# SSD scan: folding the decayed state term into the diagonal term's PSUM accumulation, with a per-head scaled C operand

A Trainium2 kernel in raw Bass, reviewed for correctness before it was run.

## The reference

~~~python
import jax, jax.numpy as jnp
from jax import lax
import numpy as np
D_MODEL = 1024
BATCH = 1
SEQ = 512
DEPTH = 2
CHUNK = 64
N_MIXERS = 2
EPS = 1e-6
SSD_EXPAND = 2
SSD_D_INNER = SSD_EXPAND * D_MODEL
SSD_HEAD_DIM = 64
SSD_N_HEADS = SSD_D_INNER // SSD_HEAD_DIM
SSD_N_GROUPS = 8
SSD_HEADS_PER_GROUP = SSD_N_HEADS // SSD_N_GROUPS
SSD_D_STATE = 128
SSD_CONV_W = 4
SSD_BC_DIM = SSD_N_GROUPS * SSD_D_STATE
SSD_CONV_DIM = SSD_D_INNER + 2 * SSD_BC_DIM
SSD_IN_DIM = SSD_D_INNER + SSD_CONV_DIM + SSD_N_HEADS
SC_WIDTH = D_MODEL
SC_CONV_W = 3
FFN_HIDDEN = 2816
FFN_CONV_W = 3
N_SSD_LAYERS = (DEPTH + 1) // 2
N_SC_LAYERS = DEPTH // 2
kernel_name = "hybrid_ssd_shortconv_convffn_sandwich"
def rms_norm(x, g):
    xf = x.astype(jnp.float32)
    y = xf * lax.rsqrt(jnp.mean(xf * xf, axis=-1, keepdims=True) + EPS)
    return (y * g.astype(jnp.float32)).astype(x.dtype)
def causal_dwconv(x, w, b=None):
    k = w.shape[0]
    length = x.shape[1]
    xp = jnp.pad(x, ((0, 0), (k - 1, 0), (0, 0)))
    out = xp[:, 0:length] * w[0]
    for t in range(1, k):
        out = out + xp[:, t:t + length] * w[t]
    if b is not None:
        out = out + b
    return out
def ssd_scan(x, dt, a_head, b_in, c_in):
    bsz, length, h, p = x.shape
    g, n = b_in.shape[2], b_in.shape[3]
    r = h // g
    nc = length // CHUNK
    xf = (x.astype(jnp.float32) * dt[..., None]).reshape(bsz, nc, CHUNK, g, r, p)
    a = (dt * a_head).reshape(bsz, nc, CHUNK, g, r)
    a = jnp.moveaxis(a, 2, -1)
    a_cs = jnp.cumsum(a, axis=-1)
    bc = b_in.astype(jnp.float32).reshape(bsz, nc, CHUNK, g, n)
    cc = c_in.astype(jnp.float32).reshape(bsz, nc, CHUNK, g, n)
    seg = a_cs[..., :, None] - a_cs[..., None, :]
    tri = jnp.tril(jnp.ones((CHUNK, CHUNK), dtype=bool))
    lmat = jnp.exp(jnp.where(tri, seg, -jnp.inf))
    cb = jnp.einsum("bclgn,bcsgn->bcgls", cc, bc)
    y_diag = jnp.einsum("bcgls,bcgrls,bcsgrp->bclgrp", cb, lmat, xf)
    decay_states = jnp.exp(a_cs[..., -1:] - a_cs)
    states = jnp.einsum("bclgn,bcgrl,bclgrp->bcgrpn", bc, decay_states, xf)
    chunk_decay = jnp.exp(a_cs[..., -1])
    def step(s, inp):
        st, dec = inp
        return s * dec[..., None, None] + st, s
    init = jnp.zeros((bsz, g, r, p, n), jnp.float32)
    _, prev = lax.scan(step, init, (jnp.moveaxis(states, 1, 0), jnp.moveaxis(chunk_decay, 1, 0)))
    prev = jnp.moveaxis(prev, 0, 1)
    y_off = jnp.einsum("bclgn,bcgrpn,bcgrl->bclgrp", cc, prev, jnp.exp(a_cs))
    return (y_diag + y_off).reshape(bsz, length, h, p)
def ssd_mixer(h, w_in, conv_w, conv_b, dt_bias, a_log, d_skip, norm_w, w_out):
    bsz, length, _ = h.shape
    zxbcdt = h @ w_in
    z = zxbcdt[..., :SSD_D_INNER]
    xbc = zxbcdt[..., SSD_D_INNER:SSD_D_INNER + SSD_CONV_DIM]
    dt_raw = zxbcdt[..., SSD_D_INNER + SSD_CONV_DIM:]
    xbc = jax.nn.silu(causal_dwconv(xbc, conv_w, conv_b))
    xs = xbc[..., :SSD_D_INNER].reshape(bsz, length, SSD_N_HEADS, SSD_HEAD_DIM)
    bs = xbc[..., SSD_D_INNER:SSD_D_INNER + SSD_BC_DIM].reshape(bsz, length, SSD_N_GROUPS, SSD_D_STATE)
    cs = xbc[..., SSD_D_INNER + SSD_BC_DIM:].reshape(bsz, length, SSD_N_GROUPS, SSD_D_STATE)
    dt = jax.nn.softplus(dt_raw.astype(jnp.float32) + dt_bias.astype(jnp.float32))
    a_head = -jnp.exp(a_log.astype(jnp.float32))
    y = ssd_scan(xs, dt, a_head, bs, cs)
    y = y + xs.astype(jnp.float32) * d_skip.astype(jnp.float32)[:, None]
    y = y.reshape(bsz, length, SSD_D_INNER).astype(h.dtype)
    y = rms_norm(y * jax.nn.silu(z), norm_w)
    return y @ w_out
def shortconv_mixer(h, w_in, conv_w, w_out):
    bcv = h @ w_in
    gb = bcv[..., :SC_WIDTH]
    gc = bcv[..., SC_WIDTH:2 * SC_WIDTH]
    v = bcv[..., 2 * SC_WIDTH:]
    u = causal_dwconv(gc * v, conv_w)
    return (gb * u) @ w_out
def conv_ffn(h, w_up, conv_w, conv_b, w_down):
    up = h @ w_up
    gate = causal_dwconv(up[..., :FFN_HIDDEN], conv_w, conv_b)
    val = up[..., FFN_HIDDEN:]
    return (jax.nn.silu(gate) * val) @ w_down
def setup_inputs(seed: int = 0) -> dict:
    key = jax.random.key(seed)
    ks = jax.random.split(key, 20)
    f32 = jnp.float32
    nrm = lambda k, shape, s: jax.random.normal(k, shape, f32) * s
    x = jax.random.normal(ks[0], (BATCH, SEQ, D_MODEL), f32)
    gains = lambda k: 1.0 + nrm(k, (DEPTH, D_MODEL), 0.02)
    dt0 = jnp.exp(jax.random.uniform(ks[8], (N_SSD_LAYERS, SSD_N_HEADS), f32,
                                     np.float32(np.log(1e-3)), np.float32(np.log(1e-1))))
    return {
        "x": x,
        "mix_pre_g": gains(ks[1]),
        "mix_post_g": gains(ks[2]),
        "ffn_pre_g": gains(ks[3]),
        "ffn_post_g": gains(ks[4]),
        "ssd_w_in": nrm(ks[5], (N_SSD_LAYERS, D_MODEL, SSD_IN_DIM), D_MODEL ** -0.5),
        "ssd_conv_w": nrm(ks[6], (N_SSD_LAYERS, SSD_CONV_W, SSD_CONV_DIM), SSD_CONV_W ** -0.5),
        "ssd_conv_b": nrm(ks[7], (N_SSD_LAYERS, SSD_CONV_DIM), 0.01),
        "ssd_dt_bias": dt0 + jnp.log(-jnp.expm1(-dt0)),
        "ssd_A_log": jnp.log(jax.random.uniform(ks[9], (N_SSD_LAYERS, SSD_N_HEADS), f32, 1.0, 16.0)),
        "ssd_D": 1.0 + nrm(ks[10], (N_SSD_LAYERS, SSD_N_HEADS), 0.1),
        "ssd_norm_w": 1.0 + nrm(ks[11], (N_SSD_LAYERS, SSD_D_INNER), 0.02),
        "ssd_w_out": nrm(ks[12], (N_SSD_LAYERS, SSD_D_INNER, D_MODEL), SSD_D_INNER ** -0.5),
        "sc_w_in": nrm(ks[13], (N_SC_LAYERS, D_MODEL, 3 * SC_WIDTH), D_MODEL ** -0.5),
        "sc_conv_w": nrm(ks[14], (N_SC_LAYERS, SC_CONV_W, SC_WIDTH), SC_CONV_W ** -0.5),
        "sc_w_out": nrm(ks[15], (N_SC_LAYERS, SC_WIDTH, D_MODEL), SC_WIDTH ** -0.5),
        "ffn_w_up": nrm(ks[16], (DEPTH, D_MODEL, 2 * FFN_HIDDEN), D_MODEL ** -0.5),
        "ffn_conv_w": nrm(ks[17], (DEPTH, FFN_CONV_W, FFN_HIDDEN), FFN_CONV_W ** -0.5),
        "ffn_conv_b": nrm(ks[18], (DEPTH, FFN_HIDDEN), 0.01),
        "ffn_w_down": nrm(ks[19], (DEPTH, FFN_HIDDEN, D_MODEL), FFN_HIDDEN ** -0.5),
    }
def reference(x, mix_pre_g, mix_post_g, ffn_pre_g, ffn_post_g,
              ssd_w_in, ssd_conv_w, ssd_conv_b, ssd_dt_bias, ssd_A_log, ssd_D,
              ssd_norm_w, ssd_w_out, sc_w_in, sc_conv_w, sc_w_out,
              ffn_w_up, ffn_conv_w, ffn_conv_b, ffn_w_down):
    for i in range(DEPTH):
        j = i // N_MIXERS
        h = rms_norm(x, mix_pre_g[i])
        if i % N_MIXERS == 0:
            m = ssd_mixer(h, ssd_w_in[j], ssd_conv_w[j], ssd_conv_b[j], ssd_dt_bias[j],
                          ssd_A_log[j], ssd_D[j], ssd_norm_w[j], ssd_w_out[j])
        else:
            m = shortconv_mixer(h, sc_w_in[j], sc_conv_w[j], sc_w_out[j])
        x = x + rms_norm(m, mix_post_g[i])
        f = conv_ffn(rms_norm(x, ffn_pre_g[i]), ffn_w_up[i], ffn_conv_w[i], ffn_conv_b[i], ffn_w_down[i])
        x = x + rms_norm(f, ffn_post_g[i])
    return x
_drawn_inputs = setup_inputs
def setup_inputs(seed=0):
    import zlib
    import numpy as np
    out = dict(_drawn_inputs(seed))
    spreads = {}
    factors = {'ffn_post_g': 3.155, 'ssd_conv_b': 3.454, 'ffn_conv_b': 6.286}
    for name, (base, spread) in spreads.items():
        noise = np.random.default_rng([zlib.crc32(name.encode()), seed]).standard_normal(out[name].shape)
        drawn = base * np.exp(spread * noise) if base else spread * noise
        out[name] = __import__('jax').numpy.asarray(drawn.astype(out[name].dtype))
    for name, factor in factors.items():
        out[name] = (out[name] * factor).astype(out[name].dtype)
    return out
~~~

## The kernel before

This version passed the check below.

Parts that the change does not touch are left out, as marked.

~~~python
from contextlib import ExitStack
import concourse.bass as bass
from concourse import mybir
F32 = mybir.dt.float32
F32R = mybir.dt.float32r
ALU = mybir.AluOpType
ACT = mybir.ActivationFunctionType
P = 128
EPS = 1e-6
KT = 8
def build(nc, x, mix_pre_g, mix_post_g, ffn_pre_g, ffn_post_g, ssd_w_in, ssd_conv_w, ssd_conv_b,
          ssd_dt_bias, ssd_A_log, ssd_D, ssd_norm_w, ssd_w_out, sc_w_in, sc_conv_w, sc_w_out,
          ffn_w_up, ffn_conv_w, ffn_conv_b, ffn_w_down, out):
    _, T, D = x.shape
    C = T // P
    DT = D // P
    DEPTH = mix_pre_g.shape[0]
    INNER = ssd_norm_w.shape[1]
    IT = INNER // P
    HEADS = ssd_D.shape[1]
    GROUPS = 8
    HG = HEADS // GROUPS
    XG = IT // GROUPS
    HX = HG // XG
    HD = P // HX
    STATE = P
    SSD_CW = ssd_conv_w.shape[1]
    CONV_T = ssd_conv_w.shape[2] // P
    W = sc_conv_w.shape[2]
    WT = W // P
    HIDDEN = ffn_conv_b.shape[1]
    FT = HIDDEN // P
    CW = ffn_conv_w.shape[1]
    LATER = T - P
    EXPS = 3 + XG * HX
    HALF_D = D // 2
    assert (T, D, C, DT, DEPTH, IT, FT, HD, CW, SSD_CW) == (512, 1024, 4, 8, 2, 16, 22, 64, 3, 4)
    def col_ssd_w(tap, t):
        return 0, tap * CONV_T + t
    def col_ssd_b(t):
        return 1, t
    GAINS = CONV_T
    def col_gain(which, layer, k):
        return 1, GAINS + which * DEPTH * DT + layer * DT + k
    NORM_W = GAINS + 2 * DEPTH * DT
    MIX_PRE, FFN_PRE = range(2)
    def col_norm_w(t):
        return 1, NORM_W + t
    def col_ffn_w(layer, tap, t):
        return 2 + layer, tap * FT + t
# ... lines 51 to 54 left out
    PAGES = {
# ... lines 56 to 63 left out
    ROWS = {n: max(at + s.shape[0] for at, s in page) for n, page in PAGES.items()}
    N_PAGE1 = len(PAGES[1])
    N_PARAM = sum(len(page) for page in PAGES.values())
# ... lines 67 to 69 left out
    AT_X, AT_B = INNER, 2 * INNER
    AT_C = AT_B + GROUPS * STATE
    AT_DT = AT_C + GROUPS * STATE
    def tall(src, at):
        return src[:, :, at:at + P], "p (k n) -> p k n"
    def flat(src, k):
        return src[k * P:(k + 1) * P, :], None
    SOURCES = []
# ... lines 78 to 81 left out
    U_OUT = len(SOURCES)
    SOURCES += [flat(ssd_w_out[0], k) for k in range(IT)]
    U_UP, U_DOWN = [0, 0], [0, 0]
    for layer in range(DEPTH):
        if layer == 1:
            U_SC = len(SOURCES)
            SOURCES += [tall(w_sc, part * W + i * P) for i in range(WT) for part in (1, 2, 0)]
            U_SCO = len(SOURCES)
# ... lines 90 to 94 left out
    U_END = len(SOURCES)
    GU = 6
    SLOTS = 5
# ... lines 98 to 108 left out
    LAST = 4
# ... lines 110 to 115 left out
    UP_BANKS = [(6, 7, 0, 1), (0, 1, 2, 3)]
    SC_BANKS = (2, 3, 4, 5, 6, 7)
    AHEAD = 3
    acs_dram = nc.dram_tensor("acs_dram", [HEADS, T], F32, kind="Internal").ap()
    ctx = ExitStack()
    with ctx:
        def sb(name, shape, dt=F32, stack=ctx):
            return stack.enter_context(nc.sbuf_tensor(name, shape, dt))
        def sem(name):
            return ctx.enter_context(nc.semaphore(name))
        bank = [ctx.enter_context(nc.psum_tensor(f"bank{n}", [P, 512], F32)) for n in range(8)]
# ... lines 127 to 132 left out
        par = sb("par", [P, 4, P])
        eps, unread = sb("eps", [P, 1]), sb("unread", [P, 1 + DEPTH])
        sums, rest_sum, q_tok = sb("sums", [P, 4, 2 * C]), sb("rest_sum", [P, 4, C]), sb("q_tok", [P, C])
        root, r_post = sb("root", [P, 4, C]), sb("r_post", [P, 4, C])
        x_sums, r_pre_tok = sb("x_sums", [P, 3, C]), sb("r_pre_tok", [P, 3, C])
        with ExitStack() as ssd:
            acs_b = sb("acs_b", [P, HG, T], stack=ssd)
            mask = sb("mask", [P, HG, T], stack=ssd)
            feat = sb("feat", [P, 4, T], stack=ssd)
            pad = sb("pad", [P, 2, SSD_CW - 1 + T], stack=ssd)
            cbm = sb("cbm", [P, T], stack=ssd)
            b_tok = sb("b_tok", [P, LATER], stack=ssd)
            xdt = sb("xdt", [P, C, HG * HD], stack=ssd)
            xdd = sb("xdd", [P, C - 1, HG * HD], stack=ssd)
            prev = sb("prev", [P, C - 1, HG * HD], stack=ssd)
            e_row = sb("e_row", [P, XG, LATER], stack=ssd)
            z_act = sb("z_act", [P, XG, T], stack=ssd)
            square, total = sb("square", [P, 2, T], stack=ssd), sb("total", [P, T], stack=ssd)
            decay, c_decay = sb("decay", [P, HG, C - 1], stack=ssd), sb("c_decay", [P, HG, C - 1], stack=ssd)
            acs_tok, dt_tok = sb("acs_tok", [P, C, HEADS], stack=ssd), sb("dt_tok", [P, C, HEADS], stack=ssd)
            d_col = sb("d_col", [P, IT], stack=ssd)
            with ExitStack() as late:
                y_hi, y_lo = sb("y_hi", [P, IT, T], F32R, late), sb("y_lo", [P, IT, T], F32R, late)
            with ExitStack() as start:
                xn_tok = sb("xn_tok", [P, C, D], stack=start)
                pages = sb("pages", [P, 4, P], stack=start)
                wdt_raw = sb("wdt_raw", [P, DT, HEADS], stack=start)
                wdt_hi, wdt_lo = sb("wdt_hi", [P, DT, P], F32R, start), sb("wdt_lo", [P, DT, P], F32R, start)
                dt_row = sb("dt_row", [HEADS, T], stack=start)
                a_log_b, dt_bias_b, d_b = (sb(n, [P, HEADS], stack=start) for n in ("a_log_b", "dt_bias_b", "d_b"))
                sum_sq, r_tok = sb("sum_sq", [P, C], stack=start), sb("r_tok", [P, C], stack=start)
                dt_u, dt_e, a_tok = (sb(n, [P, C * HEADS], stack=start) for n in ("dt_u", "dt_e", "a_tok"))
                acs_row = sb("acs_row", [HEADS, T], stack=start)
        with ExitStack() as rest:
            for n in (3, 4):
                w_hi.append(sb(f"w_hi{n}", [P, D], F32R, rest))
                w_lo.append(sb(f"w_lo{n}", [P, D], F32R, rest))
            g_row = sb("g_row", [P, D], stack=rest)
            r_row = sb("r_row", [P, 2, T], stack=rest)
            with ExitStack() as at_boundary:
                scaled = sb("scaled", [P, 2, D], stack=at_boundary)
            cpad = sb("cpad", [P, CW - 1 + T], stack=rest)
            acc, gated, side = (sb(n, [P, T], stack=rest) for n in ("acc", "gated", "side"))
            hid_hi, hid_lo = sb("hid_hi", [P, FT, T], F32R, rest), sb("hid_lo", [P, FT, T], F32R, rest)
        x_landed = [sem(f"x_landed{c}") for c in range(C)]
        page1_landed, params_landed, wdt_landed, small_landed = (
            sem(n) for n in ("page1_landed", "params_landed", "wdt_landed", "small_landed"))
        raw_landed = [sem("raw_landed0"), sem("raw_landed1")]
        acs_stored, acs_landed, g_landed, out_stored = (sem(n) for n in ("acs_stored", "acs_landed", "g_landed", "out_stored"))
        w_hi_done, w_lo_done, unit_done = sem("w_hi_done"), sem("w_lo_done"), sem("unit_done")
        consts_done, x_squared, r_tok_root, r_tok_done = (sem(n) for n in ("consts_done", "x_squared", "r_tok_root", "r_tok_done"))
        xn_ready, xn_turned, page1_turned, pages_turned, par1_done, par_done = (
            sem(n) for n in ("xn_ready", "xn_turned", "page1_turned", "pages_turned", "par1_done", "par_done"))
        wdt_cleared, wdt_split, dt_row_mm, dt_row_done = (sem(n) for n in ("wdt_cleared", "wdt_split", "dt_row_mm", "dt_row_done"))
        dt_mm, dt_act, dt_vec, acs_mm, acs_row_done, acs_tok_done, pads_done = (
            sem(n) for n in ("dt_mm", "dt_act", "dt_vec", "acs_mm", "acs_row_done", "acs_tok_done", "pads_done"))
        h0_hi_done, h0_lo_done = sem("h0_hi_done"), sem("h0_lo_done")
        evicted, seg_done, exps_done, conv_step, silu_done = (
            sem(n) for n in ("evicted", "seg_done", "exps_done", "conv_step", "silu_done"))
        cb_turned, b_tok_done, mask_step, scan_done = (sem(n) for n in ("cb_turned", "b_tok_done", "mask_step", "scan_done"))
        x_tok_turned, xdt_done, states_mm, prev0_done, state_step = (
            sem(n) for n in ("x_tok_turned", "xdt_done", "states_mm", "prev0_done", "state_step"))
        y_mm, y_step, y_hi_done, y_lo_done = (sem(n) for n in ("y_mm", "y_step", "y_hi_done", "y_lo_done"))
        squared, summed, y_sum_mm, q_done = (sem(n) for n in ("squared", "summed", "y_sum_mm", "q_done"))
        proj_done, sq_done, rest_done, root_done, scaled_done, r_post_done, x_done = (
            sem(n) for n in ("proj_done", "sq_done", "rest_done", "root_done", "scaled_done", "r_post_done", "x_done"))
        x_sq_done, x_turned, hi_done, lo_done = (sem(n) for n in ("x_sq_done", "x_turned", "hi_done", "lo_done"))
        pre_root, pre_done, row_mm, row_done, row2_done = (sem(n) for n in ("pre_root", "pre_done", "row_mm", "row_done", "row2_done"))
        gate_in, side_in, acc_done, tap_done, act_done, gated_done, hid_hi_done, hid_lo_done = (
            sem(n) for n in ("gate_in", "side_in", "acc_done", "tap_done", "act_done", "gated_done", "hid_hi_done", "hid_lo_done"))
        def one(page_col):
            return par[:, page_col[0], page_col[1]:page_col[1] + 1]
        HID0 = [0, FT, FT + WT]
        GROUP_BANKS = (6, 7, 0, 1, 0, 1)
        block = ctx.enter_context(nc.Block())
        @block.sync
        def _(sp):
            def load(u):
# ... lines 211 to 215 left out
            def load_gain(b):
                if b.nth == 0:
                    sp.wait_ge(y_lo_done, IT)
                else:
                    sp.wait_ge(scaled_done, 8 * b.nth)
# ... lines 221 to 223 left out
            for at, src in PAGES[1]:
                sp.dma_start(pages[at:at + src.shape[0], 1, :], src).then_inc(page1_landed, 16)
            sp.dma_start(wdt_raw[:], w_in[:, :, AT_DT:AT_DT + HEADS]).then_inc(wdt_landed, 16)
            load(0)
# ... lines 228 to 230 left out
            for n in (0, 2, 3):
                for at, src in PAGES[n]:
                    sp.dma_start(pages[at:at + src.shape[0], n, :], src).then_inc(params_landed, 16)
            sp.dma_start(d_b[:], ssd_D[0].partition_broadcast(P)).then_inc(small_landed, 16)
            for g in range(GROUPS):
                for u in range(GU * g, GU * g + GU):
                    if u >= 2:
                        load(u)
                    if u == GU * g + (2 if g else 4):
                        if g == 0:
                            sp.wait_ge(acs_stored, 16)
                        else:
                            sp.wait_ge(exps_done, EXPS * g)
                        sp.dma_start(acs_b[:], acs_dram[g * HG:(g + 1) * HG, :].partition_broadcast(P)).then_inc(acs_landed, 16)
            for b in back:
                first = {0: U_OUT, 1: U_UP[0], 2: U_SC, 3: U_UP[1]}[b.nth]
# ... lines 247 to 250 left out
            for c in range(C):
                for half in range(2):
                    sp.wait_ge(x_done, 8 * 3 + 2 * c + half + 1)
                    cols = slice(half * HALF_D, (half + 1) * HALF_D)
                    sp.dma_start(out[0, c * P:(c + 1) * P, cols], x_tok[:, c, cols]).then_inc(out_stored, 16)
            sp.wait_ge(out_stored, 16 * 2 * C)
        @block.gpsimd
        def _(pool):
# ... lines 259 to 270 left out
            for n in range(IT - 1):
                pool.wait_ge(squared, n + 1)
                pool.wait_ge(summed, n + 1)
                pool.tensor_tensor(total[:], total[:], square[:, n % 2, :], ALU.add).then_inc(summed, 1)
        @block.scalar
        def _(act):
# ... lines 277 to 316 left out
            act.wait_ge(dt_act, 1)
            nc.scalar.activation(dt_e[:], dt_e[:], ACT.Exp, scale=-1.0).then_inc(dt_act, 1)
            act.wait_ge(small_landed, 48)
            nc.scalar.activation(a_log_b[:], a_log_b[:], ACT.Exp).then_inc(dt_act, 1)
            act.wait_ge(dt_act, 3)
            nc.scalar.activation(dt_e[:], dt_e[:], ACT.Ln, bias=1.0).then_inc(dt_act, 1)
# ... lines 323 to 329 left out
            def conv_in(g, f, page_tile):
                act.wait_ge(unit_done, GU * g + f + 1)
                if f >= 2:
                    act.wait_ge(conv_step, 12 * g + (f - 1) * (SSD_CW - 1))
                u = bank[GROUP_BANKS[f]][:]
                nc.scalar.copy(pad[:, f % 2, SSD_CW - 1:], u)
                nc.scalar.activation(feat[:, f, :], u, ACT.Identity, bias=one(col_ssd_b(page_tile)),
                                     scale=one(col_ssd_w(SSD_CW - 1, page_tile))).then_inc(evicted, 1)
                splits_to(GU * g + f + 4)
            def conv_out(g, f):
                act.wait_ge(conv_step, 12 * g + (f + 1) * (SSD_CW - 1))
                nc.scalar.activation(feat[:, f, :], feat[:, f, :], ACT.Silu).then_inc(silu_done, 1)
            def exps(g):
                act.wait_ge(seg_done, g + 1)
                nc.scalar.activation(mask[:], mask[:], ACT.Exp).then_inc(exps_done, 1)
                for j in range(XG):
                    for h in range(HX):
                        rows = slice(h * HD, (h + 1) * HD)
                        nc.scalar.activation(e_row[rows, j, :], acs_b[rows, j * HX + h, P:], ACT.Exp).then_inc(exps_done, 1)
                nc.scalar.activation(decay[:], decay[:], ACT.Exp).then_inc(exps_done, 1)
                nc.scalar.activation(c_decay[:], acs_b[:].rearrange("p h (c l) -> p h c l", l=P)[:, :, 0:C - 1, P - 1],
                                     ACT.Exp).then_inc(exps_done, 1)
            for g in range(GROUPS):
                conv_in(g, 0, CONV_T - 2 * GROUPS + g)
                conv_in(g, 1, CONV_T - GROUPS + g)
                if g:
                    exps(g)
                    conv_in(g, 2, g * XG)
                    conv_out(g, 0)
                    conv_out(g, 1)
                else:
                    conv_out(g, 0)
                    conv_out(g, 1)
                    conv_in(g, 2, g * XG)
                    exps(g)
                conv_in(g, 3, g * XG + 1)
                conv_out(g, 2)
                act.wait_ge(cb_turned, 2 * g + 2)
                nc.scalar.copy(b_tok[:], bank[3][:, 0:LATER]).then_inc(b_tok_done, 1)
                conv_out(g, 3)
                act.wait_ge(unit_done, GU * g + 5)
                nc.scalar.activation(z_act[:, 0, :], bank[0][:], ACT.Silu).then_inc(evicted, 1)
                splits_to(GU * g + 4 + 4)
                act.wait_ge(unit_done, GU * g + 6)
                nc.scalar.activation(z_act[:, 1, :], bank[1][:], ACT.Silu).then_inc(evicted, 1)
                act.wait_ge(states_mm, 2 * g + 1)
                nc.scalar.copy(prev[:, 0, :], bank[6][:, 0:HG * HD]).then_inc(prev0_done, 1)
                splits_to(GU * g + 5 + 4)
                for j in range(XG):
                    n = XG * g + j
                    act.wait_ge(y_step, 8 * g + 4 * (j + 1))
                    nc.scalar.activation(y_hi[:, n, :], feat[:, 2 + j, :], ACT.Copy, scale=one(col_norm_w(n))).then_inc(y_hi_done, 1)
                    if n >= 2:
                        act.wait_ge(summed, n)
                    nc.scalar.activation(square[:, n % 2, :], feat[:, 2 + j, :], ACT.Square).then_inc(squared, 1)
            x_sums_so_far = [0]
            def post_sum(b, c, half):
                if 2 * c + half < 7:
                    act.wait_ge(proj_done, 7 * b.nth + 2 * c + half + 1)
                else:
                    act.wait_ge(unit_done, b.end)
                at = 2 * c + half
                if x_sums_so_far[0]:
                    act.wait_ge(x_sq_done, x_sums_so_far[0])
                nc.scalar.activation(r_row[:, half, :], bank[b.banks[c][half]][:], ACT.Square,
                                     accum_out=sums[:, b.nth, at:at + 1]).then_inc(sq_done, 1)
                act.wait_ge(sq_done, 8 * b.nth + at + 1)
                if half == 0:
                    if b.nth == 0 and c == 0:
                        act.wait_ge(q_done, 1)
                    nc.scalar.activation(rest_sum[:, b.nth, c:c + 1], sums[:, b.nth, at:at + 1], ACT.Identity,
                                         bias=q_tok[:, c:c + 1] if b.nth == 0 else eps[:], scale=1.0 / D).then_inc(rest_done, 1)
                else:
                    act.wait_ge(rest_done, C * b.nth + c + 1)
                    nc.scalar.activation(root[:, b.nth, c:c + 1], sums[:, b.nth, at:at + 1], ACT.Sqrt,
                                         bias=rest_sum[:, b.nth, c:c + 1], scale=1.0 / D).then_inc(root_done, 1)
            def pre_sum(b, c):
# ... lines 407 to 485 left out
        def _(dve):
# ... lines 487 to 493 left out
            for c in range(C):
                dve.wait_ge(r_tok_root, c + 1)
                nc.vector.reciprocal(r_tok[:, c:c + 1], r_tok[:, c:c + 1]).then_inc(r_tok_done, 1)
                dve.wait_ge(r_tok_done, c + 1)
                nc.vector.tensor_scalar(xn_tok[:, c, :], x_tok[:, c, :], r_tok[:, c:c + 1], None, ALU.mult).then_inc(xn_ready, 1)
            dve.wait_ge(par1_done, 1)
            for k in range(DT):
                dve.wait_ge(h0_hi_done, k + 1)
                nc.vector.scalar_tensor_tensor(out=h_lo[:, k, :], in0=bank[k % 6][:], scalar=one(col_gain(MIX_PRE, 0, k)),
                                               in1=h_hi[:, k, :].bitcast(F32), op0=ALU.mult, op1=ALU.subtract).then_inc(h0_lo_done, 1)
                if k == 0:
                    dve.wait_ge(wdt_split, 1)
# ... lines 506 to 513 left out
            nc.vector.tensor_tensor(dt_u[:].rearrange(per_c, c=C), bank[4][:, 0:C * HEADS].rearrange(per_c, c=C),
                                    dt_bias_b[:].unsqueeze(1).to_broadcast([P, C, HEADS]), ALU.add).then_inc(dt_vec, 1)
            nc.vector.memset(pad[:, :, 0:SSD_CW - 1], 0.0).then_inc(pads_done, 1)
            for h in range(HX):
                nc.vector.tensor_copy(d_col[h * HD:(h + 1) * HD, :], d_b[h * HD:(h + 1) * HD, :].rearrange("p (t h) -> p h t", h=HX)[:, h, :])
            dve.wait_ge(dt_act, 4)
            nc.vector.scalar_tensor_tensor(out=dt_tok[:].rearrange("p c h -> p (c h)"), in0=dt_u[:], scalar=0.0, in1=dt_e[:],
                                           op0=ALU.max, op1=ALU.add).then_inc(dt_vec, 1)
            dve.wait_ge(dt_vec, 2)
            nc.vector.scalar_tensor_tensor(out=a_tok[:].rearrange(per_c, c=C), in0=dt_tok[:], scalar=-1.0,
                                           in1=a_log_b[:].unsqueeze(1).to_broadcast([P, C, HEADS]),
                                           op0=ALU.mult, op1=ALU.mult).then_inc(dt_vec, 1)
            splits_to(3)
            dve.wait_ge(acs_mm, 2)
# ... lines 528 to 541 left out
            def conv(g, f, page_tile):
                dve.wait_ge(evicted, GU * g + f + 1)
                for tap in range(SSD_CW - 1):
                    if tap:
                        dve.wait_ge(conv_step, 12 * g + 3 * f + tap)
                    nc.vector.scalar_tensor_tensor(out=feat[:, f, :], in0=pad[:, f % 2, tap:tap + T],
                                                   scalar=one(col_ssd_w(tap, page_tile)), in1=feat[:, f, :],
                                                   op0=ALU.mult, op1=ALU.add).then_inc(conv_step, 1)
                splits_to(GU * g + f + 4)
            def by_head(ap):
                return ap.rearrange("p (h e) -> p h e", e=HD)
            for g in range(GROUPS):
                if g:
                    segments(g)
                    splits_to(GU * g + 4)
                conv(g, 0, CONV_T - 2 * GROUPS + g)
                conv(g, 1, CONV_T - GROUPS + g)
                if not g:
                    segments(g)
                conv(g, 2, g * XG)
                conv(g, 3, g * XG + 1)
                dve.wait_ge(cb_turned, 2 * g + 1)
                nc.vector.tensor_tensor(cbm[:].rearrange("p (c l) -> p c l", l=P), bank[2][:].rearrange("p (c l) -> p c l", l=P),
                                        tri[:].unsqueeze(1).to_broadcast([P, C, P]), ALU.mult).then_inc(mask_step, 1)
                dve.wait_ge(mask_step, 2 * g + 1)
                dve.wait_ge(exps_done, EXPS * (g + 1))
                nc.vector.tensor_tensor(mask[:], mask[:], cbm[:].unsqueeze(1).to_broadcast([P, HG, T]), ALU.mult).then_inc(mask_step, 1)
                splits_to(GU * g + 4 + 4)
                for j in range(XG):
                    dve.wait_ge(x_tok_turned, XG * g + j + 1)
                    nc.vector.tensor_tensor(
                        xdt[:, :, j * P:(j + 1) * P].rearrange("p c (h e) -> p c h e", e=HD),
                        bank[4 + j][:].rearrange("p (c h e) -> p c h e", c=C, e=HD),
                        dt_tok[:, :, g * HG + j * HX:g * HG + (j + 1) * HX].unsqueeze(3).to_broadcast([P, C, HX, HD]),
                        ALU.mult).then_inc(xdt_done, 1)
                dve.wait_ge(xdt_done, 3 * g + 2)
                nc.vector.tensor_tensor(
                    xdd[:].rearrange("p c (h e) -> p c h e", e=HD),
                    xdt[:, 0:C - 1, :].rearrange("p c (h e) -> p c h e", e=HD),
                    decay[:].rearrange("p h c -> p c h").unsqueeze(3).to_broadcast([P, C - 1, HG, HD]),
                    ALU.mult).then_inc(xdt_done, 1)
                dve.wait_ge(states_mm, 2 * g + 2)
                dve.wait_ge(prev0_done, g + 1)
                for c in range(1, C - 1):
                    if c > 1:
                        dve.wait_ge(state_step, 4 * g + 2 * (c - 1))
                    nc.vector.tensor_tensor(by_head(prev[:, c, :]), by_head(prev[:, c - 1, :]),
                                            c_decay[:, :, c:c + 1].to_broadcast([P, HG, HD]), ALU.mult).then_inc(state_step, 1)
                    dve.wait_ge(state_step, 4 * g + 2 * (c - 1) + 1)
                    nc.vector.tensor_tensor(prev[:, c, :], prev[:, c, :],
                                            bank[6 + c // 2][:, c % 2 * HG * HD:(c % 2 + 1) * HG * HD], ALU.add).then_inc(state_step, 1)
                splits_to(GU * g + 5 + 4)
                dve.wait_ge(evicted, GU * (g + 1))
                for j in range(XG):
                    at = 8 * g + 4 * j
                    dve.wait_ge(y_mm, XG * g + j + 1)
                    nc.vector.tensor_tensor(e_row[:, j, :], e_row[:, j, :], bank[2 + j][:, P:], ALU.mult).then_inc(y_step, 1)
                    nc.vector.scalar_tensor_tensor(out=feat[:, 2 + j, :], in0=feat[:, 2 + j, :],
                                                   scalar=d_col[:, g * XG + j:g * XG + j + 1], in1=bank[4 + j][:],
                                                   op0=ALU.mult, op1=ALU.add).then_inc(y_step, 1)
                    dve.wait_ge(y_step, at + 2)
                    nc.vector.tensor_tensor(feat[:, 2 + j, P:], feat[:, 2 + j, P:], e_row[:, j, :], ALU.add).then_inc(y_step, 1)
                    dve.wait_ge(y_step, at + 3)
                    nc.vector.tensor_tensor(feat[:, 2 + j, :], feat[:, 2 + j, :], z_act[:, j, :], ALU.mult).then_inc(y_step, 1)
                for j in range(XG):
                    n = XG * g + j
                    dve.wait_ge(y_hi_done, n + 1)
                    nc.vector.scalar_tensor_tensor(out=y_lo[:, n, :], in0=feat[:, 2 + j, :],
                                                   scalar=one(col_norm_w(n)), in1=y_hi[:, n, :].bitcast(F32),
                                                   op0=ALU.mult, op1=ALU.subtract).then_inc(y_lo_done, 1)
            def scale(b, c, half):
                at = 8 * b.nth + 2 * c + half
                cols = slice(half * HALF_D, (half + 1) * HALF_D)
                if c == 0 and half == 0:
                    dve.wait_ge(g_landed, 16 * (b.nth + 1))
                dve.wait_ge(sq_done, at + 1)
                nc.vector.tensor_tensor(scaled[:, c % 2, cols], bank[b.banks[c][half]][:], g_row[:, cols], ALU.mult).then_inc(scaled_done, 1)
            def residual(b, c):
                dve.wait_ge(root_done, C * b.nth + c + 1)
# ... lines 621 to 623 left out
                for half in range(2):
                    cols = slice(half * HALF_D, (half + 1) * HALF_D)
                    nc.vector.scalar_tensor_tensor(out=x_tok[:, c, cols], in0=scaled[:, c % 2, cols], scalar=r_post[:, b.nth, c:c + 1],
                                                   in1=x_tok[:, c, cols], op0=ALU.mult, op1=ALU.add).then_inc(x_done, 1)
            def low(b, c):
                for q in range(2):
# ... lines 630 to 636 left out
            def boundary(b):
# ... lines 638 to 663 left out
                dve.wait_ge(row_done, b.nth + 1)
            def taps(n, cols):
                dve.wait_ge(acc_done, n + 1)
                for tap in range(CW - 1):
                    if tap:
                        dve.wait_ge(tap_done, 2 * n + tap)
                    nc.vector.scalar_tensor_tensor(out=acc[:], in0=cpad[:, tap:tap + T], scalar=one(cols(tap)), in1=acc[:],
                                                   op0=ALU.mult, op1=ALU.add).then_inc(tap_done, 1)
            def low_hidden(n, t):
                dve.wait_ge(hid_hi_done, n + 1)
                nc.vector.tensor_tensor(hid_lo[:, t, :], gated[:], hid_hi[:, t, :].bitcast(F32), ALU.subtract).then_inc(hid_lo_done, 1)
            sides = [0]
            def ffn_up(layer, t):
                u, n = U_UP[layer] + 2 * t, HID0[2 * layer] + t
                banks = [UP_BANKS[layer][2 * (t % 2) + half] for half in range(2)]
                dve.wait_ge(unit_done, u + 1)
                nc.vector.tensor_tensor(cpad[:, CW - 1:], bank[banks[0]][:], r_row[:, 0, :], ALU.mult).then_inc(gate_in, 1)
                splits_to(u + 4)
                taps(n, lambda tap: col_ffn_w(layer, tap, t))
                dve.wait_ge(unit_done, u + 2)
                nc.vector.tensor_tensor(side[:], bank[banks[1]][:], r_row[:, 0, :], ALU.mult).then_inc(side_in, 1)
                sides[0] += 1
                splits_to(u + 5)
                dve.wait_ge(side_in, sides[0])
                dve.wait_ge(act_done, HID0[layer] + t + 1 if layer == 0 else FT + t + 1)
                nc.vector.tensor_tensor(gated[:], side[:], acc[:], ALU.mult).then_inc(gated_done, 1)
                low_hidden(n, t)
            def sc_in(i):
                u, n = U_SC + 3 * i, HID0[1] + i
                banks = [SC_BANKS[3 * (i % 2) + part] for part in range(3)]
                dve.wait_ge(unit_done, u + 1)
                nc.vector.tensor_tensor(side[:], bank[banks[0]][:], r_row[:, 1, :], ALU.mult).then_inc(side_in, 1)
                sides[0] += 1
                splits_to(u + 4)
                dve.wait_ge(side_in, sides[0])
                dve.wait_ge(unit_done, u + 2)
                nc.vector.tensor_tensor(cpad[:, CW - 1:], side[:], bank[banks[1]][:], ALU.mult).then_inc(gate_in, 1)
                splits_to(u + 5)
                taps(n, lambda tap: col_sc_w(tap, i))
                dve.wait_ge(unit_done, u + 3)
                nc.vector.tensor_tensor(side[:], bank[banks[2]][:], r_row[:, 0, :], ALU.mult).then_inc(side_in, 1)
                sides[0] += 1
                splits_to(u + 6)
                dve.wait_ge(side_in, sides[0])
                dve.wait_ge(tap_done, 2 * n + 2)
                nc.vector.tensor_tensor(gated[:], side[:], acc[:], ALU.mult).then_inc(gated_done, 1)
                low_hidden(n, i)
            def clear_pad(n):
# ... lines 712 to 718 left out
            clear_pad(3)
            nc.vector.tensor_tensor(r_row[:, 1, :], r_row[:, 0, :], r_row[:, 0, :], ALU.mult).then_inc(row2_done, 1)
            dve.wait_ge(row2_done, 1)
            for i in range(WT):
# ... lines 723 to 729 left out
        def _(pe):
# ... lines 731 to 812 left out
            for c in range(C):
# ... lines 814 to 818 left out
                if c == 1:
                    pe.wait_ge(page1_landed, 16 * N_PAGE1)
                    nc.tensor.transpose(bank[6][:, 0:ROWS[1]], pages[0:ROWS[1], 1, :], ident[0:ROWS[1], 0:ROWS[1]]).then_inc(page1_turned, 1)
                if c < C - 2:
                    keep_warm(4, 7)
# ... lines 824 to 842 left out
            def turn_acs():
# ... lines 844 to 847 left out
                last.then_inc(acs_mm, 1)
                nc.tensor.matmul(bank[3][:, 0:C * HEADS], tri[:], a_tok[:], start=True, stop=True).then_inc(acs_mm, 1)
            pe.wait_ge(par1_done, 1)
            unit(0, bank[GROUP_BANKS[0]][:], behind={1: turn_dt, 3: turn_pages})
            pe.wait_ge(dt_row_done, 1)
            unit(1, bank[GROUP_BANKS[1]][:], behind={2: turn_acs})
            for g in range(GROUPS):
# ... lines 855 to 858 left out
                unit(u + 3, bank[GROUP_BANKS[3]][:])
                pe.wait_ge(silu_done, 4 * g + 2)
                if g == 0:
                    pe.wait_ge(acs_row_done, 1)
                    pe.wait_ge(acs_tok_done, 1)
                for c in range(C):
                    span = slice(c * P, (c + 1) * P)
                    last = nc.tensor.matmul(bank[2][:, span], feat[:, 0, span], feat[:, 1, span], start=True, stop=True)
                last.then_inc(cb_turned, 1)
                for c in range(C - 1):
                    last = nc.tensor.transpose(bank[3][:, c * P:(c + 1) * P], feat[:, 0, c * P:(c + 1) * P], ident[:])
                last.then_inc(cb_turned, 1)
                pe.wait_ge(evicted, GU * g + 3)
                unit(u + 4, bank[GROUP_BANKS[4]][:])
                for j in range(XG):
                    pe.wait_ge(silu_done, 4 * g + 3 + j)
                    for c in range(C):
                        last = nc.tensor.transpose(bank[4 + j][:, c * P:(c + 1) * P], feat[:, 2 + j, c * P:(c + 1) * P], ident[:])
                    last.then_inc(x_tok_turned, 1)
                unit(u + 5, bank[GROUP_BANKS[5]][:])
                pe.wait_ge(b_tok_done, g + 1)
                pe.wait_ge(xdt_done, 3 * g + 3)
                for c in range(C - 1):
                    last = nc.tensor.matmul(bank[6 + c // 2][:, c % 2 * HG * HD:(c % 2 + 1) * HG * HD], b_tok[:, c * P:(c + 1) * P],
                                            xdd[:, c, :], start=True, stop=True)
                    if c:
                        last.then_inc(states_mm, 1)
                pe.wait_ge(mask_step, 2 * g + 2)
                for j in range(XG):
                    for h in range(HX):
                        for c in range(C):
                            cols = slice(j * P + h * HD, j * P + (h + 1) * HD)
                            last = nc.tensor.matmul(bank[4 + j][h * HD:(h + 1) * HD, c * P:(c + 1) * P], xdt[:, c, cols],
                                                    mask[:, j * HX + h, c * P:(c + 1) * P], start=True, stop=True)
                last.then_inc(scan_done, 1)
                pe.wait_ge(prev0_done, g + 1)
                pe.wait_ge(state_step, 4 * (g + 1))
                for j in range(XG):
                    for c in range(1, C):
                        last = nc.tensor.matmul(bank[2 + j][:, c * P:(c + 1) * P], prev[:, c - 1, j * P:(j + 1) * P],
                                                feat[:, 1, c * P:(c + 1) * P], start=True, stop=True)
                    last.then_inc(y_mm, 1)
                if g < GROUPS - 1:
                    unit(u + GU, bank[GROUP_BANKS[0]][:])
                    unit(u + GU + 1, bank[GROUP_BANKS[1]][:])
            def y_landed(k):
                pe.wait_ge(y_lo_done, k + 1)
            def z_taken():
                pe.wait_ge(evicted, GU * GROUPS)
            def y_taken():
                pe.wait_ge(y_step, 8 * (GROUPS - 1) + 6)
            def sum_y():
                pe.wait_ge(summed, IT)
                for c in range(C):
                    nc.tensor.matmul(bank[5][:, c:c + 1], total[:, c * P:(c + 1) * P], ones[:], start=c == 0, stop=False)
                pe.wait_ge(squared, IT)
                for c in range(C):
                    last = nc.tensor.matmul(bank[5][:, c:c + 1], square[:, (IT - 1) % 2, c * P:(c + 1) * P], ones[:],
                                            start=False, stop=c == C - 1)
                last.then_inc(y_sum_mm, 1)
            def q_taken():
# ... lines 920 to 963 left out
_INS = ["x", "mix_pre_g", "mix_post_g", "ffn_pre_g", "ffn_post_g", "ssd_w_in", "ssd_conv_w", "ssd_conv_b", "ssd_dt_bias",
        "ssd_A_log", "ssd_D", "ssd_norm_w", "ssd_w_out", "sc_w_in", "sc_conv_w", "sc_w_out", "ffn_w_up", "ffn_conv_w",
        "ffn_conv_b", "ffn_w_down"]
def kernel(**inputs):
# ... lines 968 to 972 left out
    for name in _INS:
        a = np.ascontiguousarray(inputs[name])
        arrays[f"in_{name}"] = a
        args.append(nc.dram_tensor(f"in_{name}", a.shape, mybir.dt.from_np(a.dtype), kind="ExternalInput").ap())
    args.append(nc.dram_tensor("out_0", inputs["x"].shape, F32, kind="ExternalOutput").ap())
# ... lines 978 to 981 left out
~~~

## The change

The inter-chunk part of the SSD output is no longer formed unscaled in banks 2 and 3 and then multiplied and added on VectorE. Instead `c_exp` holds C times exp of the cumulative decay for each head of the group, and TensorE accumulates `prev` against `c_exp` directly onto the intra-chunk product in `bank[4 + j]`. This removes two VectorE steps per tile and shortens the tail of each group. The ScalarE exponentials shrink from four half-partition instructions to one full-width one, and the semaphore counts are restated for the shorter sequence.

~~~diff
--- before.py
+++ after.py
@@ -31,9 +31,9 @@
     HIDDEN = ffn_conv_b.shape[1]
     FT = HIDDEN // P
     CW = ffn_conv_w.shape[1]
     LATER = T - P
-    EXPS = 3 + XG * HX
+    EXPS = 4
     HALF_D = D // 2
     assert (T, D, C, DT, DEPTH, IT, FT, HD, CW, SSD_CW) == (512, 1024, 4, 8, 2, 16, 22, 64, 3, 4)
     def col_ssd_w(tap, t):
         return 0, tap * CONV_T + t
@@ -144,9 +144,9 @@
             b_tok = sb("b_tok", [P, LATER], stack=ssd)
             xdt = sb("xdt", [P, C, HG * HD], stack=ssd)
             xdd = sb("xdd", [P, C - 1, HG * HD], stack=ssd)
             prev = sb("prev", [P, C - 1, HG * HD], stack=ssd)
-            e_row = sb("e_row", [P, XG, LATER], stack=ssd)
+            c_exp = sb("c_exp", [P, HG, LATER], stack=ssd)
             z_act = sb("z_act", [P, XG, T], stack=ssd)
             square, total = sb("square", [P, 2, T], stack=ssd), sb("total", [P, T], stack=ssd)
             decay, c_decay = sb("decay", [P, HG, C - 1], stack=ssd), sb("c_decay", [P, HG, C - 1], stack=ssd)
             acs_tok, dt_tok = sb("acs_tok", [P, C, HEADS], stack=ssd), sb("dt_tok", [P, C, HEADS], stack=ssd)
@@ -191,9 +191,9 @@
             sem(n) for n in ("evicted", "seg_done", "exps_done", "conv_step", "silu_done"))
         cb_turned, b_tok_done, mask_step, scan_done = (sem(n) for n in ("cb_turned", "b_tok_done", "mask_step", "scan_done"))
         x_tok_turned, xdt_done, states_mm, prev0_done, state_step = (
             sem(n) for n in ("x_tok_turned", "xdt_done", "states_mm", "prev0_done", "state_step"))
-        y_mm, y_step, y_hi_done, y_lo_done = (sem(n) for n in ("y_mm", "y_step", "y_hi_done", "y_lo_done"))
+        c_exp_done, y_mm, y_step, y_hi_done, y_lo_done = (sem(n) for n in ("c_exp_done", "y_mm", "y_step", "y_hi_done", "y_lo_done"))
         squared, summed, y_sum_mm, q_done = (sem(n) for n in ("squared", "summed", "y_sum_mm", "q_done"))
         proj_done, sq_done, rest_done, root_done, scaled_done, r_post_done, x_done = (
             sem(n) for n in ("proj_done", "sq_done", "rest_done", "root_done", "scaled_done", "r_post_done", "x_done"))
         x_sq_done, x_turned, hi_done, lo_done = (sem(n) for n in ("x_sq_done", "x_turned", "hi_done", "lo_done"))
@@ -341,12 +341,11 @@
                 nc.scalar.activation(feat[:, f, :], feat[:, f, :], ACT.Silu).then_inc(silu_done, 1)
             def exps(g):
                 act.wait_ge(seg_done, g + 1)
                 nc.scalar.activation(mask[:], mask[:], ACT.Exp).then_inc(exps_done, 1)
-                for j in range(XG):
-                    for h in range(HX):
-                        rows = slice(h * HD, (h + 1) * HD)
-                        nc.scalar.activation(e_row[rows, j, :], acs_b[rows, j * HX + h, P:], ACT.Exp).then_inc(exps_done, 1)
+                if g:
+                    act.wait_ge(y_mm, g)
+                nc.scalar.activation(c_exp[:], acs_b[:, :, P:], ACT.Exp).then_inc(exps_done, 1)
                 nc.scalar.activation(decay[:], decay[:], ACT.Exp).then_inc(exps_done, 1)
                 nc.scalar.activation(c_decay[:], acs_b[:].rearrange("p h (c l) -> p h c l", l=P)[:, :, 0:C - 1, P - 1],
                                      ACT.Exp).then_inc(exps_done, 1)
             for g in range(GROUPS):
@@ -376,9 +375,9 @@
                 nc.scalar.copy(prev[:, 0, :], bank[6][:, 0:HG * HD]).then_inc(prev0_done, 1)
                 splits_to(GU * g + 5 + 4)
                 for j in range(XG):
                     n = XG * g + j
-                    act.wait_ge(y_step, 8 * g + 4 * (j + 1))
+                    act.wait_ge(y_step, 4 * g + 2 * (j + 1))
                     nc.scalar.activation(y_hi[:, n, :], feat[:, 2 + j, :], ACT.Copy, scale=one(col_norm_w(n))).then_inc(y_hi_done, 1)
                     if n >= 2:
                         act.wait_ge(summed, n)
                     nc.scalar.activation(square[:, n % 2, :], feat[:, 2 + j, :], ACT.Square).then_inc(squared, 1)
@@ -566,8 +565,11 @@
                 dve.wait_ge(mask_step, 2 * g + 1)
                 dve.wait_ge(exps_done, EXPS * (g + 1))
                 nc.vector.tensor_tensor(mask[:], mask[:], cbm[:].unsqueeze(1).to_broadcast([P, HG, T]), ALU.mult).then_inc(mask_step, 1)
                 splits_to(GU * g + 4 + 4)
+                dve.wait_ge(silu_done, 4 * g + 2)
+                nc.vector.tensor_tensor(c_exp[:], c_exp[:], feat[:, 1, P:].unsqueeze(1).to_broadcast([P, HG, LATER]),
+                                        ALU.mult).then_inc(c_exp_done, 1)
                 for j in range(XG):
                     dve.wait_ge(x_tok_turned, XG * g + j + 1)
                     nc.vector.tensor_tensor(
                         xdt[:, :, j * P:(j + 1) * P].rearrange("p c (h e) -> p c h e", e=HD),
@@ -592,17 +594,14 @@
                                             bank[6 + c // 2][:, c % 2 * HG * HD:(c % 2 + 1) * HG * HD], ALU.add).then_inc(state_step, 1)
                 splits_to(GU * g + 5 + 4)
                 dve.wait_ge(evicted, GU * (g + 1))
                 for j in range(XG):
-                    at = 8 * g + 4 * j
-                    dve.wait_ge(y_mm, XG * g + j + 1)
-                    nc.vector.tensor_tensor(e_row[:, j, :], e_row[:, j, :], bank[2 + j][:, P:], ALU.mult).then_inc(y_step, 1)
+                    at = 4 * g + 2 * j
+                    dve.wait_ge(y_mm, g + 1)
                     nc.vector.scalar_tensor_tensor(out=feat[:, 2 + j, :], in0=feat[:, 2 + j, :],
                                                    scalar=d_col[:, g * XG + j:g * XG + j + 1], in1=bank[4 + j][:],
                                                    op0=ALU.mult, op1=ALU.add).then_inc(y_step, 1)
-                    dve.wait_ge(y_step, at + 2)
-                    nc.vector.tensor_tensor(feat[:, 2 + j, P:], feat[:, 2 + j, P:], e_row[:, j, :], ALU.add).then_inc(y_step, 1)
-                    dve.wait_ge(y_step, at + 3)
+                    dve.wait_ge(y_step, at + 1)
                     nc.vector.tensor_tensor(feat[:, 2 + j, :], feat[:, 2 + j, :], z_act[:, j, :], ALU.mult).then_inc(y_step, 1)
                 for j in range(XG):
                     n = XG * g + j
                     dve.wait_ge(y_hi_done, n + 1)
@@ -888,17 +887,20 @@
                     for h in range(HX):
                         for c in range(C):
                             cols = slice(j * P + h * HD, j * P + (h + 1) * HD)
                             last = nc.tensor.matmul(bank[4 + j][h * HD:(h + 1) * HD, c * P:(c + 1) * P], xdt[:, c, cols],
-                                                    mask[:, j * HX + h, c * P:(c + 1) * P], start=True, stop=True)
+                                                    mask[:, j * HX + h, c * P:(c + 1) * P], start=c == 0, stop=False)
                 last.then_inc(scan_done, 1)
+                pe.wait_ge(c_exp_done, g + 1)
                 pe.wait_ge(prev0_done, g + 1)
                 pe.wait_ge(state_step, 4 * (g + 1))
                 for j in range(XG):
-                    for c in range(1, C):
-                        last = nc.tensor.matmul(bank[2 + j][:, c * P:(c + 1) * P], prev[:, c - 1, j * P:(j + 1) * P],
-                                                feat[:, 1, c * P:(c + 1) * P], start=True, stop=True)
-                    last.then_inc(y_mm, 1)
+                    for h in range(HX):
+                        for c in range(1, C):
+                            cols = slice(j * P + h * HD, j * P + (h + 1) * HD)
+                            last = nc.tensor.matmul(bank[4 + j][h * HD:(h + 1) * HD, c * P:(c + 1) * P], prev[:, c - 1, cols],
+                                                    c_exp[:, j * HX + h, (c - 1) * P:c * P], start=False, stop=c == C - 1)
+                last.then_inc(y_mm, 1)
                 if g < GROUPS - 1:
                     unit(u + GU, bank[GROUP_BANKS[0]][:])
                     unit(u + GU + 1, bank[GROUP_BANKS[1]][:])
             def y_landed(k):
~~~

## The check

The check is the build for the chip, then a run in the instruction-level simulator with its race detector on. The run must end, and the outputs must be finite and agree with the reference within bounds. The ways it can end:

A. it passes
B. a data race: two accesses to the same memory (SBUF, PSUM or DRAM) that nothing orders, a PSUM bank conflict among them
C. a semaphore race: a wait that different increments can meet, or an increment or clear that is not ordered with a wait and can change what the wait sees
D. deadlock or hang: instructions wait on each other for ever, whether the build finds the cycle, the simulator stops, or the run times out
E. NaN or inf turns up in an output or on the way
F. wrong values: finite, but they differ from the reference by more than the check allows
G. a read of memory that was never written or still holds another tile's data, or an access out of bounds
H. the build refuses the kernel: no space, an operand or instruction that the hardware rules do not allow, or a check of the builder such as low-precision accumulation
I. the chip stops the program with an error

## The review, before the run

**Mathematics and layout.** `acs_b` is broadcast over partitions and `feat[:, 1, :]` holds C with state on partitions. So `c_exp[n, h, l]` becomes exp(acs[h, l])·C[n, l] for l ≥ 128. The matmul pairs `prev[:, c - 1, cols]` with columns `(c - 1) * P:c * P`, which is the right chunk, and writes 64 rows at `h * HD`. This is sound.

**PSUM accumulation.** In each bank and head, `start=c == 0` clears the written-bits of the whole bank over that head's two quadrants. Chunks 1 to 3 therefore overwrite the old transposes. The later `start=False` matmuls add onto chunks 1 to 3. The two heads use separate quadrants, so neither clears the other; this matches the zero-region rule on the Trainium skill's PSUM page. Columns of chunk 0 never see `stop`, but `sum_y` already uses that idiom.

**`c_exp` ordering.**
- ACT writes it in `exps(g)` and DVE waits `exps_done` ≥ `EXPS * (g + 1)`. The four increments are mask, c_exp, decay and c_decay, so `EXPS = 4` is right, and the SP wait for reloading `acs_b` follows it.
- DVE multiplies in place after `silu_done` ≥ 4g+2, and PE waits `c_exp_done` ≥ g+1.
- ACT rewrites it only after `y_mm` ≥ g. There is no cycle here, because `conv_in(g, 1)` has already waited for a unit that PE issues after that increment.

**`feat[:, 1]` reuse.** DVE is a new reader. The next writer, ACT in `conv_in(g + 1, 1)`, waits on a unit that PE issues after `c_exp_done`, so the read is ordered.

**Bank 4 and 5 reads.** DVE waits `y_mm` ≥ g+1, and PE increments it once after all accumulating matmuls. The next group's transposes follow `silu_done`, which depends on later DVE convolutions. This is safe.

**`y_step` counts.** Before, each tile made four increments, giving 8 per group and 64 in all. Now each tile makes two: the `scalar_tensor_tensor` with `d_col` and the multiply by `z_act`. That gives 4 per group and 4·8 = 32 in all.
- The DVE wait `at + 1` with `at = 4 * g + 2 * j` is right.
- The ACT wait `4 * g + 2 * (j + 1)` is right, and reaches exactly 32 in the last group.
- PE's `y_taken()` still reads `pe.wait_ge(y_step, 8 * (GROUPS - 1) + 6)`, and no hunk touches it. That is 8·7+6 = 62.

Under the old numbering, 62 was the second step of the last tile: the moment `bank[5]` had been read, with bank 3 read just before. Under the new numbering that moment is 4·7+3 = 31. The counter stops at 32, so 62 can never be reached.

The call site is among the omitted lines. However, `y_taken` sits with `y_landed`, `z_taken`, `sum_y` and `q_taken` as guards of the output projection and the norm sum. Something must protect `bank[5]` before `sum_y` starts a group there. Once PE reaches this wait it stops for ever. The projection's `proj_done` and `unit_done` then never arrive, and ACT and DVE block in the boundary.

This stale threshold deserves the least trust. It sits after all eight SSD groups, so those should run correctly before the program stalls.

**Space.** `e_row` took 2·384·4 = 3072 bytes per partition and `c_exp` takes 6144. The SSD stack with `y_hi` and `y_lo` is already large. My estimate is about 206 KiB of roughly 208 KiB, with some declarations unseen, so a small risk of refusal remains.

**Numerics.** The exponent is of non-positive cumulative decay, so the factors stay at or below 1, and the operands remain fp32.

Chances: A 4%, B 2%, C 1%, D 87%, E 0.5%, F 1%, G 0.5%, H 3.5%, I 0.5%.

Forecast: D

## The result

The version deadlocked.

~~~text
DeadlockException: Deadlock detected!
simulate(): machine quiescent with 55 timeline(s) still parked — deadlock:
  core 0 I-11323: parked on SemWait { wait: SyncWait { sync_type: semaphore, id: 96, ant_name: Some("barrier_Pool_Activation_PE_DVE_SP_gather"), wait_mode: sem_ge_imm, wait_value: Some(4), wait_reg: None }, receive_overhead_ns: 8 }
  core 0 I-11346: parked on DeviceAcquire { device: Engine { engine: Activation, component: WAIT_STAGE }, role: OTHER, parts: DeviceParts { mask: 65535, mode: 0 } }
  core 0 I-1189: parked on SemWait { wait: SyncWait { sync_type: semaphore, id: 161, ant_name: Some("y_sum_mm"), wait_mode: sem_ge_imm, wait_value: Some(1), wait_reg: None }, receive_overhead_ns: 8 }
  core 0 I-1190: parked on DeviceAcquire { device: Engine { engine: Activation, component: WAIT_STAGE }, role: OTHER, parts: DeviceParts { mask: 65535, mode: 0 } }
  core 0 I-1192: parked on DeviceAcquire { device: Engine { engine: Activation, component: WAIT_STAGE }, role: OTHER, parts: DeviceParts { mask: 65535, mode: 0 } }
  core 0 I-194: parked on SemWait { wait: SyncWait { sync_type: semaphore, id: 115, ant_name: Some("w_lo_done"), wait_mode: sem_ge_imm, wait_value: Some(54), wait_reg: None }, receive_overhead_ns: 0 }
  core 0 I-3136: parked on SemWait { wait: SyncWait { sync_type: semaphore, id: 114, ant_name: Some("w_hi_done"), wait_mode: sem_ge_imm, wait_value: Some(54), wait_reg: None }, receive_overhead_ns: 7 }
  core 0 I-3138: parked on DeviceAcquire { device: Engine { engine: DVE, component: WAIT_STAGE }, role: OTHER, parts: DeviceParts { mask: 65535, mode: 0 } }
  core 0 I-3140: parked on DeviceAcquire { device: Engine { engine: DVE, component: WAIT_STAGE }, role: OTHER, parts: DeviceParts { mask: 65535, mode: 0 } }
  core 0 I-3142: parked on DeviceAcquire { device: Engine { engine: DVE, component: WAIT_STAGE }, role: OTHER, parts: DeviceParts { mask: 65535, mode: 0 } }
  core 0 I-3144: parked on DeviceAcquire { device: Engine { engine: DVE, component: WAIT_STAGE }, role: OTHER, parts: DeviceParts { mask: 65535, mode: 0 } }
  core 0 I-3146: parked on DeviceAcquire { device: Engine { engine: DVE, component: WAIT_STAGE }, role: OTHER, parts: DeviceParts { mask: 65535, mode: 0 } }
  core 0 I-3148: parked on DeviceAcquire { device: Engine { engine: DVE, component: WAIT_STAGE }, role: OTHER, parts: DeviceParts { mask: 65535, mode: 0 } }
  core 0 I-3150: parked on DeviceAcquire { device: Engine { engine: DVE, component: WAIT_STAGE }, role: OTHER, parts: DeviceParts { mask: 65535, mode: 0 } }
[cut]
~~~

## The repair

A later version passed the same check. Against the failing version:

~~~diff
--- before.py
+++ after.py
@@ -902,19 +902,19 @@
                 last.then_inc(y_mm, 1)
                 if g < GROUPS - 1:
                     unit(u + GU, bank[GROUP_BANKS[0]][:])
                     unit(u + GU + 1, bank[GROUP_BANKS[1]][:])
             def y_landed(k):
                 pe.wait_ge(y_lo_done, k + 1)
             def z_taken():
                 pe.wait_ge(evicted, GU * GROUPS)
             def y_taken():
-                pe.wait_ge(y_step, 8 * (GROUPS - 1) + 6)
+                pe.wait_ge(y_step, 4 * (GROUPS - 1) + 3)
             def sum_y():
                 pe.wait_ge(summed, IT)
                 for c in range(C):
                     nc.tensor.matmul(bank[5][:, c:c + 1], total[:, c * P:(c + 1) * P], ones[:], start=c == 0, stop=False)
                 pe.wait_ge(squared, IT)
                 for c in range(C):
                     last = nc.tensor.matmul(bank[5][:, c:c + 1], square[:, (IT - 1) % 2, c * P:(c + 1) * P], ones[:],
                                             start=False, stop=c == C - 1)
                 last.then_inc(y_sum_mm, 1)
~~~

## Why

**The fault.** The change shortens DVE's output steps but leaves one reader of their counter on the old numbering. Each tile used to make four `y_step` increments, so the counter ended at 8·8 = 64. Now each tile makes two, from the `scalar_tensor_tensor` with `d_col` and from the multiply by `z_act`. That is 4 per group and 4·8 = 32 over all groups.

The DVE wait (`at + 1` with `at = 4 * g + 2 * j`) and the ACT wait (`4 * g + 2 * (j + 1)`) were renumbered. On PE, `y_taken()` was not: `pe.wait_ge(y_step, 8 * (GROUPS - 1) + 6)` asks for 8·7 + 6 = 62.

**Waiter and holder.** In code order, the waiter is a PE wait for the part after PE's group loop. The only increments of `y_step` printed are in DVE's group loop. That loop does not depend on the late PE wait, so it runs to its end and leaves the counter at 32. No later DVE instruction that is printed raises it. The root is therefore not a cycle but a threshold above the counter's final value.

**How the message comes about.**
- In the code printed, `y_sum_mm` is incremented only by the last matmul of `sum_y()`. I-1189 waits for `y_sum_mm` ≥ 1, and the two instructions printed after it are parked on acquiring the Activation wait stage. So ACT is waiting for a PE sum that never finished.
- I-3136 waits for `w_hi_done` ≥ 54, with DVE instructions queued behind it. The largest `splits_to` argument printed in the DVE group loop is 6·7 + 5 + 4 = 51. A wait for 54 fits DVE being past that loop.
- I-194 waits for `w_lo_done` ≥ 54, the low half of the same weight splitting. This looks like a consequence further down the chain, since the splitting of later units halts with ACT and DVE.
- I-11323 is at a barrier that needs four arrivals, and the count never reaches four.

**The repair.** It changes one line, to `pe.wait_ge(y_step, 4 * (GROUPS - 1) + 3)`, which is 31. In the last group with j = 1, `at` is 30, and increment 31 is the `scalar_tensor_tensor` that reads `bank[5]`. The old 62 named that same instruction: `at` was 60, 61 read `bank[3]` and 62 read `bank[5]`. The read of `bank[3]` as an output term has gone, so 31 is the exact translation.

This is a cure and does not merely silence the check. The wait still holds PE until the scan result has been read, and the repaired version passed with the race detector on. Deleting the wait could be weaker (not run, and the call site is left out). The first wait in `sum_y()`, on `summed`, follows from squares up to tile 14 in the printed Pool loop, and so need not follow tile 15's read of `bank[5]`.

Nothing else changed between the failing and the passing version. The shared accumulation in `bank[4 + j]`, the ordering of `c_exp`, `EXPS = 4` and the larger buffer had no part in the failure, and they stand as they were.

**Not settled.** The tool's list is cut, and the lines kept do not include PE's own parked wait. The call of `y_taken` and the bodies of `load` and `splits_to` are left out. So the exact use of PSUM that the wait protects, and the engine of I-194 and of I-11323, are inferred.

## On a chip

The same program would hang on a chip, since no increment printed carries `y_step` from 32 to 62. This rests on the code's counts and on the wait being reached, as the run indicates; the Trainium skill's page "Debugging Trainium Hangs" names unsatisfiable semaphore waits among the kernel-level causes of a hang and describes the timeout that ends such a run.

## The review in hindsight

The review was right. The deciding step was to list every use of `y_step` rather than only the lines in the diff, and to find that `y_taken()` "still reads `pe.wait_ge(y_step, 8 * (GROUPS - 1) + 6)`, and no hunk touches it". It set 62 against a final count of 32 and gave 31 as the number that keeps the old meaning, which is the value the repair uses.

It noted that the call site was left out and argued from the neighbouring guards that the wait is really used. The run bears this out.

Its account of the aftermath was less exact. It had ACT and DVE blocked in the boundary for want of `proj_done` and `unit_done`. The tool shows ACT waiting for `y_sum_mm` and DVE for `w_hi_done` ≥ 54. The lines that place those waits are left out, and the difference does not touch the cause.

The space risk it kept at 3.5% did not materialise: the failing version reached simulation, and the repaired one passed with the same buffers.

## What to carry to other kernels

When a change alters how many times a semaphore is incremented per trip, search the whole kernel for every wait on that semaphore, including helpers on other engines that run after the loop. Compare each threshold with the counter's new final value: where the semaphore is only ever incremented, a threshold above it can never be met. Then restate each wait by the event it stood for, here the last tile's read of `bank[5]`, and recompute its number.
